# A change to a kernel

A Trainium2 kernel in Tile. Each change is traced through the code before it is run; then its result is given, and at the end why.

## The inputs

From the reference program:

~~~python
D_MODEL = 1024
BATCH = 1
SEQ = 256
DEPTH = 1
GRID_W = 64
CTX_LEN = 256
HEAD_DIM = 64
ATT_HEADS = 8
ATT_KV_HEADS = 2
ATT_GROUPS = ATT_HEADS // ATT_KV_HEADS
ATT_DIM = ATT_HEADS * HEAD_DIM
KV_DIM = ATT_KV_HEADS * HEAD_DIM
WINDOW = 128
BLOCK = 128
ROPE_BASE = 10000.0
ATT_SCALE = HEAD_DIM ** -0.5
NEG_INF = -1e30
RWKV_HEADS = 8
RWKV_DIM = RWKV_HEADS * HEAD_DIM
DECAY_LORA = 64
ICL_LORA = 64
GATE_LORA = 128
GN_EPS = 64e-5
N_EXPERTS = 32
TOP_K = 4
D_EXPERT = D_MODEL
SWIGLU_LIMIT = 7.0
SWIGLU_ALPHA = 1.702
MOE_BLOCK = 128
RMS_EPS = 1e-6
ATT_COLS = ATT_DIM + 2 * KV_DIM
RWKV_SIZES = (RWKV_DIM, RWKV_DIM, RWKV_DIM, DECAY_LORA, DECAY_LORA, ICL_LORA, ICL_LORA, GATE_LORA)
RWKV_COLS = sum(RWKV_SIZES)
RWKV_OFFSETS = tuple(int(o) for o in np.cumsum(RWKV_SIZES)[:-1])
GATE_COLS = 2 * D_MODEL
PROJ_COLS = ATT_COLS + RWKV_COLS + GATE_COLS
F32 = jnp.float32
kernel_name = 'hybrid_gqa_rwkv7_moe_diffusion_layer'
~~~

The reference program's inputs, by name, type and shape:

~~~text
x: float32 [1, 256, 1024]
c: float32 [1, 1024]
ctx: float32 [1, 256, 1024]
c_ctx: float32 [1024]
w_ada: float32 [1, 1024, 6144]
b_ada: float32 [1, 6144]
g_pre_mix: float32 [1, 1024]
g_post_mix: float32 [1, 1024]
g_pre_ffn: float32 [1, 1024]
g_post_ffn: float32 [1, 1024]
w_in: float32 [1, 1024, 4736]
b_in: float32 [1, 4736]
mu_prev: float32 [1, 1920]
mu_next: float32 [1, 1920]
att_sinks: float32 [1, 8]
w0_f: float32 [1, 512]
w0_b: float32 [1, 512]
w2_f: float32 [1, 64, 512]
w2_b: float32 [1, 64, 512]
a0_f: float32 [1, 512]
a0_b: float32 [1, 512]
a2_f: float32 [1, 64, 512]
a2_b: float32 [1, 64, 512]
g2: float32 [1, 128, 512]
k_k: float32 [1, 512]
k_a: float32 [1, 512]
r_k: float32 [1, 8, 64]
ln_x_w: float32 [1, 512]
ln_x_b: float32 [1, 512]
w_up_att: float32 [1, 512, 1024]
w_up_rwkv: float32 [1, 512, 1024]
w_out: float32 [1, 1024, 1024]
w_router: float32 [1, 1024, 32]
b_router: float32 [1, 32]
w_gate_up: float32 [1, 32, 1024, 2048]
b_gate_up: float32 [1, 32, 2048]
w_down: float32 [1, 32, 1024, 1024]
b_down: float32 [1, 32, 1024]
~~~

## The kernel

This version passes the check below. Parts that the changes do not touch are left out, as marked.

~~~python
import math
from contextlib import ExitStack
import concourse.bass as bass
import concourse.tile as tile
from concourse import mybir
from concourse._compat import with_exitstack
F32 = mybir.dt.float32
I32 = mybir.dt.int32
AF = mybir.ActivationFunctionType
ALU = mybir.AluOpType
PSUM = bass.MemoryType.PSUM
AX = mybir.AxisListType
D = 1024
T = 256
NE = 32
# ... lines 16 to 22 left out
SLOT = 64
SPILL = True
K0, WL, AL, R0, V0, GL, KA, VA, Q0, G0 = 0, 4, 5, 6, 10, 14, 15, 16, 17, 22
NT_IN = 38
_PC = {}
def _layout():
    o = 0
    for name, n in (("c", 16), ("bada", 16), ("gpre", 8), ("rb", 15), ("mup", 15), ("mun", 15),
                    ("qb", 4), ("kb", 1), ("w0", 8), ("a0", 8), ("kk", 4), ("ka", 4), ("rk", 4),
                    ("lnw", 4), ("lnb", 4), ("gb", 16)):
# ... lines 33 to 35 left out
NPC = _layout()
CO = {}
def _clayout():
    o = 0
    for name, n in (("bones", 128), ("cen", 128), ("rot", 128), ("cos", 256), ("sin", 256),
                    ("am0", 128), ("am1", 128), ("sm0", 128), ("sm1", 128), ("scan", 512)):
# ... lines 42 to 48 stand in the diff
NCO = _clayout()
@with_exitstack
def kernel_body(ctx: ExitStack, tc: tile.TileContext, A, out, dbg=None, stop=None):
    nc = tc.nc
    PE, V, S, G = nc.tensor, nc.vector, nc.scalar, nc.gpsimd
    dma = nc.sync.dma_start
    def mm(o, lhsT, rhs, start=True, stop=True):
        PE.matmul(o, lhsT, rhs, start=start, stop=stop)
    def show(name, ap):
        if dbg is not None and name in dbg:
            dma(dbg[name], ap)
    psum = ctx.enter_context(tc.tile_pool(name="psum", bufs=1, space=PSUM))
    heap = ctx.enter_context(tc.tile_pool(name="heap", bufs=1))
    work = ctx.enter_context(tc.tile_pool(name="work", bufs=1))
    keep = ctx.enter_context(tc.tile_pool(name="keep", bufs=1))
    dram = ctx.enter_context(tc.tile_pool(name="dram", bufs=1, space=bass.MemoryType.DRAM))
    banks = {"pm": 4, "pf": 2, "pa": 2}
    works = {"wz": 4, "we": 5}
    def view(t, shape, p0=0):
        n = 1
        for d in shape[1:]:
            n *= d
        v = t[p0:p0 + shape[0], 0:n]
        if len(shape) == 3:
            v = v.rearrange("p (a b) -> p a b", b=shape[2])
        elif len(shape) == 4:
            v = v.rearrange("p (a b c) -> p a b c", b=shape[2], c=shape[3])
        return v
    def bank(tag, shape=(128, 512)):
        return view(psum.tile([128, 512], F32, tag=tag, name=tag, bufs=banks[tag]), shape)
    def U(slot, name, shape=(128, 2048)):
        return view(heap.tile([128, 2048], F32, tag="u" + slot, name=name), shape)
    def W(tag, name, shape):
        return view(work.tile([128, 520], F32, tag=tag, name=name, bufs=works[tag]), shape)
    def small(name, n, bufs=2):
        return work.tile([128, n], F32, tag=name, name=name, bufs=bufs)
    cst2 = keep.tile([128, NCO - 2048], F32, name="cst2")
    pc = keep.tile([128, NPC], F32, name="pc")
    dma(pc, A["pcol"])
    dma(cst2, A["cst"][:, 2048:])
    xin = []
    for i in range(2):
        t = U(("a3", "a4")[i], "xin", (128, 2, D))
# ... lines 92 to 101 stand in the diff
        t = cst
        if o >= 2048:
            t, o = cst2, o - 2048
        return t[:, o + a:o + (n if b is None else b)]
    def P(name, i=0, n=None):
        o, m = _PC[name]
        return pc[:, o + i:o + i + (1 if n is None else n)]
    ident = C("ident")
    silu = keep.tile([128, 8, 2], F32, name="silu")
    cT = keep.tile([128, 8, 32], F32, name="cT")
    G.memset(cT, 0.0)
    cv = P("c", 0, 16).rearrange("p (k r) -> p k r", r=2)
    S.activation(silu, cv, AF.Tanh, scale=0.5)
    V.tensor_scalar(silu, silu, 1.0, 0.5, op0=ALU.add, op1=ALU.mult)
# ... lines 116 to 119 left out
        S.activation(junk, src, AF.Square, accum_out=ss)
# ... lines 121 to 124 left out
    hTs = [U(f"h{i}", f"hT{i}", (128, 4, 512)) for i in range(2)]
    def hT(k):
        return hTs[k // 4][:, k % 4, :]
    for i in range(4):
        rs = rms_scale(xin[i], "a5")
        V.tensor_scalar(xin[i], xin[i], rs, None, op0=ALU.mult)
    for k in range(8):
        tp = bank("pm", (128, 4, 128))
        for i in range(4):
            PE.transpose(tp[:, i, :], xin[i][:, k * 128:(k + 1) * 128], ident)
        if k % 2:
# ... lines 136 to 187 stand in the diff
    V.tensor_tensor(c0, P("mup", 0, 15), P("mun", 0, 15), op=ALU.add)
    V.tensor_scalar(c0, c0, -1.0, 1.0, op0=ALU.mult, op1=ALU.add)
    V.tensor_tensor(bc0, P("rb", 0, 15), c0, op=ALU.mult)
    V.tensor_scalar(hw0, P("w0", 0, 8), 0.5, None, op0=ALU.mult)
    V.tensor_scalar(ha0, P("a0", 0, 8), 0.5, None, op0=ALU.mult)
    V.tensor_scalar(hka, P("ka", 0, 4), 0.5, None, op0=ALU.mult)
    V.tensor_scalar(oka, P("ka", 0, 4), -0.5, 1.0, op0=ALU.mult, op1=ALU.add)
    V.tensor_scalar(nkkc, P("kk", 0, 4), -1.0, None, op0=ALU.mult)
    V.tensor_scalar(qb8, P("qb", 0, 4), ATT_SCALE, None, op0=ALU.mult)
    hgb = keep.tile([128, 16], F32, name="hgb")
    V.tensor_scalar(hgb, P("gb", 0, 16), 0.5, None, op0=ALU.mult)
    sinks = keep.tile([128, 8], F32, name="sinks")
    dma(sinks, A["sinks"].partition_broadcast(128))
    bvr = keep.tile([128, 128], F32, name="bvr")
    dma(bvr, A["bv"].partition_broadcast(128))
# ... lines 203 to 209 stand in the diff
        u = W("wz", "zu", (128, 512))
        psv = ps.rearrange("p (s t) -> p s t", t=256)
        uv = u[:, 0:n].rearrange("p (s t) -> p s t", t=256)
        S.activation(zp[:, 0:ns, 1:257], psv, AF.Identity, bias=P("rb", ti))
        S.activation(uv, psv, AF.Identity, bias=bc0[:, ti:ti + 1], scale=c0[:, ti:ti + 1])
        V.scalar_tensor_tensor(uv, zp[:, 0:ns, 0:256], P("mup", ti), uv, op0=ALU.mult, op1=ALU.add)
        V.scalar_tensor_tensor(dst.rearrange("p (s t) -> p s t", t=256), zp[:, 0:ns, 2:258], P("mun", ti), uv,
                               op0=ALU.mult, op1=ALU.add)
    kf, nkk = U("a3", "kf", (128, 4, 512)), U("a4", "nkk", (128, 4, 512))
    misc = U("a2", "thal", (128, 4, 512))
    th, al, gl = misc[:, 0], misc[:, 1], misc[:, 2, 0:256]
    rks = U("a5", "rks", (128, 2, 4, 256))
    rf, ksum = rks[:, 0], rks[:, 1]
# ... lines 223 to 241 stand in the diff
    bkt0 = [U(f"b{d}", f"bkt0{d}", (128, 8, 4, 64)) for d in range(2)]
    dr_ch = dram.tile([2, 4, 128, 4, 448], F32, name="drch")
    dr_m = [dram.tile([2, 64, 8, 4, 64], F32, name=f"dm{s}") for s in range(2)]
    nfeat = [0]
    def chunks(t):
        return t.rearrange("p (c t) -> p c t", t=64)
    def feat(j, d):
        dp = slice(d * 64, d * 64 + 64)
# ... lines 250 to 256 left out
        ps = bank("pm")
        mm(ps, lora[dp, 0, j * 128:(j + 1) * 128], th[dp])
        tm = U("t0", "tm", (128, 4, 512))
        ld, cb, ti, kfac = (tm[:, q] for q in range(4))
        S.activation(ld, ps, AF.Tanh, scale=0.5, bias=hw0[:, d * 4 + j:d * 4 + j + 1])
# ... lines 262 to 270 left out
        S.activation(Ei, chunks(cb), AF.Exp, scale=-1.0)
# ... lines 272 to 277 left out
        ps = bank("pm")
        mm(ps, lora[dp, 1, j * 128:(j + 1) * 128], al[dp])
        S.activation(ti, ps, AF.Tanh, scale=0.5, bias=ha0[:, d * 4 + j:d * 4 + j + 1])
        S.activation(kfac, ti, AF.Identity, scale=hka[:, j:j + 1], bias=oka[:, j:j + 1])
# ... lines 282 to 296 left out
        for par in range(2):
            pr = slice(par * 64, par * 64 + 64)
# ... lines 299 to 318 left out
        for par in range(2):
            dma(dr_m[1][d, :, 2 * j + par], xt[0:64, :, par * 128:par * 128 + 64])
        for par in range(2):
            pr = slice(par * 64, par * 64 + 64)
# ... lines 323 to 332 left out
        ps = bank("pm", (128, 256))
# ... lines 334 to 336 left out
    qT = view(qkv[:, 0:1024], (128, 4, 256))
    kT = qkv[:, 1024:1536]
    vt = view(qkv[:, 1536:2048], (128, 4, 128))
    def rope(raw, dst):
        ps = bank("pf", (128, 256))
# ... lines 342 to 345 left out
        V.tensor_tensor(dst, dst, t, op=ALU.add)
    def att_keys():
        ps = proj(KA, 512)
        kraw = W("wz", "kraw", (128, 512))
        S.activation(kraw, ps, AF.Identity, bias=P("kb"))
        rope(kraw[:, 0:256], kT[:, 0:256])
        G.tensor_copy(kT[:, 256:512], kraw[:, 256:512])
    def att_values():
        w = load_in(VA)
        ps = bank("pf", (128, 4, 128))
        for i in range(4):
            for k in range(8):
                mm(ps[:, i, :], hT(k)[:, i * 128:(i + 1) * 128], w[:, k, :], k == 0, k == 7)
        V.tensor_tensor(vt, ps, bvr.unsqueeze(1).to_broadcast([128, 4, 128]), op=ALU.add)
    def att_queries(j):
        ps = proj(Q0 + j, 256)
        qraw = W("wz", "qraw", (128, 256))
        S.activation(qraw, ps, AF.Identity, bias=qb8[:, j:j + 1], scale=ATT_SCALE)
        rope(qraw, qT[:, j, :])
    def gate_low():
        shifted(GL, 256, gl)
        S.activation(gl, gl, AF.Tanh, scale=0.5)
        V.tensor_scalar(gl, gl, 0.5, 0.5, op0=ALU.mult, op1=ALU.add)
# ... lines 369 to 371 left out
    shifted(R0 + 1, 256, rf[:, 1])
    feat(0, 1)
    shifted(V0 + 1, 512, vf[:, 1])
    feat(1, 0)
    shifted(R0 + 2, 256, rf[:, 2])
    feat(1, 1)
    shifted(V0 + 2, 512, vf[:, 2])
    feat(2, 0)
    shifted(R0 + 3, 256, rf[:, 3])
    feat(2, 1)
    shifted(V0 + 3, 512, vf[:, 3])
# ... lines 383 to 388 stand in the diff
        mm(ps, lora[:, 2, j * 128:(j + 1) * 128], gl)
        S.activation(ggate[:, j, :], ps, AF.Copy)
    for par in range(2):
        G.tensor_copy(LCl[:, :, par:8:2, :].rearrange("p d j c -> p j d c"), LCP[par * 64:par * 64 + 64])
    def token_values(s, slot):
        cb0 = 4 - 4 * s
        xu = U(slot, f"xu{s}", (128, 8, 4, 64))
        for c2 in range(2):
            ps = bank("pm", (128, 4, 128))
            for j in range(4):
                PE.transpose(ps[:, j, :], vf[:, j, (cb0 + 2 * c2) * 64:(cb0 + 2 * c2 + 2) * 64], ident)
# ... lines 400 to 403 left out
    def inverse(s, slots):
        t1 = U(slots[0], "Mu").rearrange("l (m s t) -> l m s t", m=2, t=32)
# ... lines 406 to 428 left out
    def join(s, dx, slots):
# ... lines 430 to 434 left out
        for d in range(2):
# ... lines 436 to 438 left out
            l0, r0 = d * 64 + d * 32, d * 32
# ... lines 440 to 458 left out
    rows = [slice(0, 64), slice(64, 128)]
    yb = U("a4", "yb", (128, 2, 4, T))
    yT, attT = yb[:, 0], yb[:, 1]
    seen = set()
    def chain_step(s, i, fac, xu, Tt, nxt, first, last):
        cb0 = 4 - 4 * s
        cs = (i, 3 - i)
        x0 = [xu[0:64, :, c, :] for c in cs]
# ... lines 467 to 475 left out
        ex = [None, None]
# ... lines 477 to 497 left out
        def write():
            tile_n, cols_n = nxt
            for d in range(2):
                dst = tile_n[0:64, :, cols_n[d], :]
# ... lines 502 to 509 left out
        if s == 1:
            yp = bank("pm", (128, 2, 4, 64))
            for d in range(2):
                for h in range(8):
                    j, par = divmod(h, 2)
                    pr = rows[par]
                    _, _, rside, r = fac(d, h)
# ... lines 517 to 538 left out
    def fac1(ct):
        def f(d, h):
            j, par = divmod(h, 2)
# ... lines 542 to 553 left out
    for j in range(4):
        ps = bank("pm", (128, 256))
        mm(ps, C("cen"), yT[:, j])
        cen = W("we", "cen", (128, 256))
        S.activation(cen, ps, AF.Copy)
        sq = W("we", "gsq", (128, 256))
        V.tensor_tensor(sq, cen, cen, op=ALU.mult)
        ps2 = bank("pm", (128, 256))
        mm(ps2, C("bones"), sq)
        V.tensor_scalar(sq, ps2, 1.0 / 64, GN_EPS, op0=ALU.mult, op1=ALU.add)
        S.activation(sq, sq, AF.Sqrt)
        V.reciprocal(sq, sq)
        V.scalar_tensor_tensor(cen, cen, P("lnw", j), sq, op0=ALU.mult, op1=ALU.mult)
# ... lines 567 to 617 stand in the diff
        sg = U(("a6", "a1")[b], f"sg{b}", (128, 8, 256))
        for i in range(8):
            ps = proj(G0 + 8 * b + i, 256)
            S.activation(sg[:, i], ps, AF.Tanh, bias=hgb[:, 8 * b + i:8 * b + i + 1], scale=0.5)
            G.tensor_scalar(sg[:, i], sg[:, i], 0.5, 0.5, op0=ALU.mult, op1=ALU.add)
        gates.append(sg)
    wu = [U(("w0", "w1", "h0", "h1")[i], f"wu{i}", (128, 2, 1024)) for i in range(4)]
    for i in range(4):
        dma(wu[i], A["wup"][:, 2 * i:2 * i + 2])
    mg_t = U("a2", "merged", (128, 8, 256))
    for b in range(2):
        src = (attT, yT)[b]
        for t in range(8):
            ps = bank("pf", (128, 256))
            for k in range(4):
                mm(ps, wu[2 * b + k // 2][:, k % 2, t * 128:(t + 1) * 128], src[:, k], k == 0, k == 3)
            if b == 0:
                V.tensor_tensor(mg_t[:, t], ps, gates[0][:, t], op=ALU.mult)
            else:
# ... lines 637 to 674 stand in the diff
    x2t = U("q0", "x2", (128, 2, D))
    dma(x2t, A["xc"][0:T].rearrange("(i p) d -> p i d", p=128))
    hft = U("a3", "hf", (128, 2, D))
    x2 = [x2t[:, i] for i in range(2)]
    hf = [hft[:, i] for i in range(2)]
    for i in range(2):
        mx = [bank("pm") for _ in range(2)]
        ss = small("ssm", 2)
        for h in range(2):
            for k in range(8):
                mm(mx[h], mg_t[:, k, i * 128:(i + 1) * 128], wo[k // 2][:, k % 2, h * 512:(h + 1) * 512], k == 0, k == 7)
            S.activation(W("wz", "mj", (128, 512)), mx[h], AF.Square, accum_out=ss[:, h:h + 1])
# ... lines 687 to 689 left out
        V.reciprocal(ss[:, 0:1], ss[:, 0:1])
        for h in range(2):
            hs = slice(h * 512, h * 512 + 512)
            t = W("wz", "mx", (128, 512))
            V.scalar_tensor_tensor(t, mx[h], ss[:, 0:1], Gm[:, hs], op0=ALU.mult, op1=ALU.mult)
            V.tensor_tensor(x2[i][:, hs], x2[i][:, hs], t, op=ALU.add)
        rs = rms_scale(x2[i], "a5")
        V.scalar_tensor_tensor(hf[i], x2[i], rs, Af, op0=ALU.mult, op1=ALU.mult)
        V.tensor_tensor(hf[i], hf[i], Sf, op=ALU.add)
# ... lines 699 to 712 stand in the diff
            for k in range(4):
                PE.transpose(ps[:, k, :], hf[i][:, (4 * q + k) * 128:(4 * q + k + 1) * 128], ident)
            S.activation(hfT[i][:, 4 * q:4 * q + 4], ps, AF.Copy)
# ... lines 716 to 739 stand in the diff
            mm(ps, ones, mask[:, 0], True, False)
        mm(ps, C("tri"), mask[:, i], i == 0, True)
        V.scalar_tensor_tensor(posm[:, i], ps, 1.0, mask[:, i], op0=ALU.add, op1=ALU.mult)
        V.tensor_scalar(posm[:, i], posm[:, i], -1.0, None, op0=ALU.add)
# ... lines 744 to 754 stand in the diff
    dma(bgu, A["bgu"])
# ... lines 756 to 770 stand in the diff
        for i in range(2):
            o3, g3 = (t[:, i].rearrange("p (n s) -> p n s", s=SLOT) for t in (oh, og))
            pm = posm[:, i, e:e + n]
            if base:
                pb = small("pb", 4)
                V.tensor_scalar(pb[:, 0:n], pm, -float(base), None, op0=ALU.add)
                pm = pb[:, 0:n]
            V.tensor_tensor(o3, iota.unsqueeze(1).to_broadcast([128, n, SLOT]),
                            pm.unsqueeze(2).to_broadcast([128, n, SLOT]), op=ALU.is_equal)
            G.tensor_tensor(g3, o3, gate[:, i, e:e + n].unsqueeze(2).to_broadcast([128, n, SLOT]), op=ALU.mult)
        return oh, og
    def gather(oh, n, dst):
        w = n * SLOT
        per = 512 // w
        for k0 in range(0, 8, per):
            ps = bank("pa", (128, per, w))
            for k in range(per):
# ... lines 788 to 794 stand in the diff
                for h in range(2):
                    c = m * 1024 + h * 512
                    mm(gu[m][h * 64:h * 64 + 64], xT[:, k], wg[k][:, c:c + 512], k == 0, k == 7)
        gus = [W("wz", f"gus{m}", (128, 512)) for m in range(2)]
        S.activation(gus[0], gu[0], AF.Copy)
        V.tensor_copy(gus[1], gu[1])
        fT = []
        for m in range(2):
            ps = bank("pf", (128, 4, 128))
            for b in range(4):
                PE.transpose(ps[:, b, :], gus[m][:, b * 128:(b + 1) * 128], ident)
            t = W("wz", f"f{m}", (128, 8, 64))
            V.tensor_tensor(t, ps.rearrange("p b (h s) -> p (b h) s", h=2),
                            bgu[:, m, e].unsqueeze(2).to_broadcast([128, 8, 64]), op=ALU.add)
            fT.append(t)
        g, u = fT
        V.tensor_scalar(g, g, LIMIT, None, op0=ALU.min)
        V.tensor_scalar(u, u, LIMIT, -LIMIT, op0=ALU.min, op1=ALU.max)
        sg = W("wz", "sgm", (128, 8, 64))
        S.activation(sg, g, AF.Tanh, scale=0.5 * ALPHA)
# ... lines 815 to 820 stand in the diff
                k = hh * 4 + b
                for n in range(2):
                    ro = (n ^ par) * 64
                    mm(dn[ro:ro + 64], hT[:, b, hh], wd[k // 2][:, k % 2, n * 512:(n + 1) * 512],
                       b == 0 and hh == 0, b == 3 and hh == 1)
        pr = slice(par * 64, par * 64 + 64)
        for n in range(2):
            ro = (n ^ par) * 64
            S.activation(yt[n][pr], dn[ro:ro + 64], AF.Copy, scale=0.5)
    def combine(og, cols, rows, yt, W):
        ps = bank("pf", (128, 2, 128))
        for i in range(2):
            PE.transpose(ps[0:rows, i], og[:, i, cols], ident)
        gt = W("wz", "gt", (128, 2, 128))
        S.activation(gt[0:rows], ps[0:rows], AF.Copy)
        for i in range(2):
            for n in range(2):
# ... lines 838 to 863 stand in the diff
        if r == 0:
# ... lines 865 to 896 stand in the diff
        V.tensor_tensor(y[:, i], y[:, i], x2t[:, i], op=ALU.add)
        dma(out[i * 128:(i + 1) * 128, :], y[:, i])
def pack(inputs):
    import numpy as np
    f = np.float32
    g = {k: np.asarray(v) for k, v in inputs.items()}
    def cols(v):
        return np.asarray(v).reshape(-1, 128).T
# ... lines 905 to 922 left out
    parts = {
        "c": np.stack([cols(g["c"][0]), cols(g["c_ctx"])], -1).reshape(128, 16),
        "bada": cols(g["b_ada"][0][:2048]),
        "gpre": cols(g["g_pre_mix"][0]),
        "rb": bt[:, 0:15], "mup": cols(g["mu_prev"][0][rwt]), "mun": cols(g["mu_next"][0][rwt]),
        "qb": bt[:, Q0:Q0 + 4], "kb": bt[:, KA:KA + 1],
        "w0": np.concatenate([cols(g["w0_f"][0]), cols(g["w0_b"][0])], 1),
        "a0": np.concatenate([cols(g["a0_f"][0]), cols(g["a0_b"][0])], 1),
        "kk": cols(g["k_k"][0]), "ka": cols(g["k_a"][0]), "rk": cols(g["r_k"][0].reshape(-1)),
        "lnw": cols(g["ln_x_w"][0]), "lnb": cols(g["ln_x_b"][0]),
        "gb": bt[:, G0:G0 + 16],
    }
    pcol = np.zeros((128, NPC), f)
# ... lines 936 to 942 stand in the diff
    def put(name, v):
        a, n = CO[name]
        cst[:, a:a + n] = v
    i = np.arange(128)
    put("ident", np.eye(128))
    blk = (i[:, None] // 64 == i[None, :] // 64)
    put("bones", blk)
    put("cen", np.eye(128) - blk / 64.0)
    rot = np.zeros((128, 128), f)
# ... lines 952 to 962 left out
    put("cos", np.cos(ang.astype(f)))
    put("sin", np.sin(ang.astype(f)))
    put("am0", np.where(i[None, :] <= i[:, None], 0.0, -1e30))
    put("am1", np.where(i[None, :] >= i[:, None], 0.0, -1e30))
    s64, t64 = (i % 64)[:, None], (i % 64)[None, :]
    incl = (i >= 64)[None, :]
    put("sm0", np.where(incl, s64 <= t64, s64 < t64))
# ... lines 970 to 978 stand in the diff
    wur = g["w_up_rwkv"][0].reshape(4, 128, 1024)
    o["wup"] = np.concatenate([wua, wur], 0).transpose(1, 0, 2)
    o["wout"] = g["w_out"][0].reshape(8, 128, 1024).transpose(1, 0, 2)
    o["wr"] = g["w_router"][0].reshape(8, 128, 32).transpose(1, 0, 2)
    o["br"] = g["b_router"][0].reshape(1, 32)
    wgu = g["w_gate_up"][0].reshape(32, 8, 128, 1024, 2)
    o["wgu"] = np.ascontiguousarray(wgu.transpose(0, 1, 2, 4, 3)).reshape(32, 8, 128, 2048)
    o["wdn"] = np.ascontiguousarray(g["w_down"][0].reshape(32, 4, 2, 128, 1024).transpose(0, 1, 3, 2, 4))
    bgu = g["b_gate_up"][0].reshape(32, 2, 4, 128, 2)
    o["bgu"] = bgu.transpose(3, 4, 0, 2, 1).reshape(128, 2, 32, 8)
    o["bdn"] = g["b_down"][0]
# ... lines 990 to 1003 left out
~~~

## The check

Each version is built for the chip and then run in the instruction-level simulator with its race detector on. The run must end, and the outputs must be finite and agree with the reference within bounds. A version can fail by a data race, a semaphore race, a deadlock, NaN or inf, wrong values, a read of memory that it has not written, or a refusal by the build. The simulator fills memory that was never written with NaN and refuses most reads of bytes that still belong to an earlier tile. Tile gives a tile its slot at its first write; tiles of one tag take their slots in the order in which the code first writes them, while other ready work may be reordered; a deadlock over slots is found when the kernel is built.

## Change 1, to the kernel above

~~~diff
--- before.py
+++ after.py
@@ -42,7 +42,7 @@
         CO[name] = (o, n)
         o += n
     o = 2048
-    for name, n in (("ident", 128), ("tri", 128)):
+    for name, n in (("ident", 128), ("tri", 128), ("one", 2)):
         CO[name] = (o, n)
         o += n
     return o
@@ -92,10 +92,11 @@
         dma(t, A["xc"][i * 256:(i + 1) * 256].rearrange("(i p) d -> p i d", p=128))
         xin += [t[:, 0, :], t[:, 1, :]]
     wa = []
-    for k in range(8):
-        w = U(("s0", "s1", "b0", "b1", "x0", "x1", "j0", "j1")[k], "wa")
-        dma(w, A["wada"][k * 128:(k + 1) * 128, 0:2048])
+    for i in range(8):
+        w = U(("x0", "x1", "j0", "j1", "s0", "s1", "b0", "b1")[i], "wa")
         wa.append(w)
+        if i < 4:
+            dma(w, A["wada1"][0, i])
     cst = U("c", "cst")
     def C(name, a=0, b=None):
         o, n = CO[name]
@@ -136,52 +137,66 @@
             S.activation(hT(k), tp.rearrange("p a b -> p (a b)"), AF.Copy)
         else:
             V.tensor_copy(hT(k), tp.rearrange("p a b -> p (a b)"))
-    mrow = bank("pf")
-    for k in range(8):
-        for j in range(4):
-            mm(mrow[32 * j:32 * j + 32], cT[:, k, :], wa[k][:, j * 512:(j + 1) * 512], k == 0, k == 7)
-    mrs = W("wz", "mrs", (128, 512))
-    V.tensor_copy(mrs, mrow)
-    mtp = bank("pf", (128, 4, 128))
-    for b in range(4):
-        PE.transpose(mtp[:, b, :], mrs[:, b * 128:(b + 1) * 128], ident)
-    mod = keep.tile([128, 4, 4, 2], F32, name="mod")
-    V.tensor_tensor(mod, mtp.rearrange("p b (j r) -> p j b r", r=32)[:, :, :, 0:2],
-                    P("bada", 0, 16).rearrange("p (j b) -> p j b", b=4).unsqueeze(3).to_broadcast([128, 4, 4, 2]),
-                    op=ALU.add)
-    gb = P("gpre", 0, 8).rearrange("p (j b) -> p j b", b=4).unsqueeze(3).to_broadcast([128, 2, 4, 2])
-    V.scalar_tensor_tensor(mod[:, 2:4], mod[:, 2:4], 1.0, gb, op0=ALU.add, op1=ALU.mult)
-    for k in range(8):
-        for r in range(2):
-            dst = hT(k)[:, r * 256:(r + 1) * 256]
-            sc = mod[:, 2 + k // 4, k % 4, r:r + 1]
-            sh = mod[:, k // 4, k % 4, r:r + 1]
-            if r == 0:
-                S.activation(dst, dst, AF.Identity, bias=sh, scale=sc)
-            else:
-                V.tensor_scalar(dst, dst, sc, sh, op0=ALU.mult, op1=ALU.add)
+    mod = keep.tile([128, 2, 2, 4, 2], F32, name="mod")
+    def modulation(hf):
+        mrow = bank("pa")
+        for kk in range(4):
+            for kp in range(2):
+                for j in range(2):
+                    r0 = 64 * kp + 32 * j
+                    mm(mrow[r0:r0 + 32], cT[:, 2 * kk + kp, :],
+                       wa[4 * hf + kk][:, kp * 1024 + j * 512:kp * 1024 + j * 512 + 512], kk == 0, kk == 3)
+        mrs = W("wz", "mrs", (128, 512))
+        V.tensor_copy(mrs, mrow)
+        mtp = bank("pa", (128, 4, 128))
+        for b in range(4):
+            PE.transpose(mtp[:, b, :], mrs[:, b * 128:(b + 1) * 128], ident)
+        m5 = mtp.rearrange("p b (q j r) -> p q j b r", q=2, r=32)[:, :, :, :, 0:2]
+        ba = P("bada", 0, 16).rearrange("p (j h b) -> p j h b", h=2, b=4)[:, :, hf]
+        md = mod[:, :, hf]
+        V.tensor_tensor(md, m5[:, 0], ba.unsqueeze(3).to_broadcast([128, 2, 4, 2]), op=ALU.add)
+        V.tensor_tensor(md, m5[:, 1], md, op=ALU.add)
+        gb = P("gpre", 4 * hf, 4).unsqueeze(2).to_broadcast([128, 4, 2])
+        V.scalar_tensor_tensor(mod[:, 1, hf], mod[:, 1, hf], 1.0, gb, op0=ALU.add, op1=ALU.mult)
+        for b in range(4):
+            for r in range(2):
+                dst = hT(4 * hf + b)[:, r * 256:(r + 1) * 256]
+                sc, sh = mod[:, 1, hf, b, r:r + 1], mod[:, 0, hf, b, r:r + 1]
+                if r == 0:
+                    S.activation(dst, dst, AF.Identity, bias=sh, scale=sc)
+                else:
+                    V.tensor_scalar(dst, dst, sc, sh, op0=ALU.mult, op1=ALU.add)
+    pairs = {}
+    def load_in(ti):
+        p = ti // 2
+        if p not in pairs:
+            n = len(pairs)
+            pairs[p] = U(("w0", "w1", "t0")[n if n < 3 else (n - 3) % 2], "win", (128, 2, 1024))
+            dma(pairs[p], A["win"][p].rearrange("p a k c -> p a (k c)"))
+        return pairs[p][:, ti % 2].rearrange("p (k c) -> p k c", c=128)
+    def proj(ti, n, tag="pf", ps=None, ks=range(8)):
+        w = load_in(ti)
+        if ps is None:
+            ps = bank(tag, (128, n))
+        for k in ks:
+            mm(ps, w[:, k, :], hT(k)[:, 0:n], k == 0, k == 7)
+        return ps
+    for ti in range(0, 6, 2):
+        load_in(ti)
+    for i in range(4, 8):
+        dma(wa[i], A["wada1"][1, i - 4])
+    dma(cst, A["cst"][:, 0:2048])
+    lora = U("a1", "lora", (128, 3, 512))
+    dma(lora, A["lora"])
+    modulation(0)
+    first = [proj(ti, 512, "pf" if ti < 2 else "pm", ks=range(4)) for ti in range(6)]
+    modulation(1)
     for i in range(2):
         show(f"hT{i}", hTs[i])
     if stop == "hT":
         return
-    pairs = {}
-    def load_in(ti):
-        p = ti // 2
-        if p not in pairs:
-            pairs[p] = U(f"w{len(pairs) % 2}", "win", (128, 2, 1024))
-            dma(pairs[p], A["win"][p].rearrange("p a k c -> p a (k c)"))
-        return pairs[p][:, ti % 2].rearrange("p (k c) -> p k c", c=128)
-    def proj(ti, n):
-        w = load_in(ti)
-        ps = bank("pf", (128, n))
-        for k in range(8):
-            mm(ps, w[:, k, :], hT(k)[:, 0:n], k == 0, k == 7)
-        return ps
-    load_in(K0)
-    dma(cst, A["cst"][:, 0:2048])
-    lora = U("a1", "lora", (128, 3, 512))
-    load_in(K0 + 2)
-    dma(lora, A["lora"])
+    for ti in range(6):
+        proj(ti, 512, ps=first[ti], ks=range(4, 8))
     dpc = keep.tile([128, 64], F32, name="dpc")
     c0, bc0, hw0, ha0, hka, oka = (dpc[:, a:b] for a, b in ((0, 15), (15, 30), (30, 38), (38, 46), (46, 50), (50, 54)))
     nkkc, qb8 = dpc[:, 54:58], dpc[:, 58:62]
@@ -203,7 +218,7 @@
     ones = keep.tile([128, 128], F32, name="ones")
     G.memset(ones, 1.0)
     def shifted(ti, n, dst):
-        ps = proj(ti, n)
+        ps = first[ti] if ti < 6 else proj(ti, n)
         ns = n // 256
         zp = W("wz", "zp", (128, 2, 258))
         G.memset(zp[:, 0:ns, 0:258:257], 0.0)
@@ -223,19 +238,40 @@
     vf = U("a6", "vf", (128, 4, 512))
     for j in range(4):
         shifted(K0 + j, 512, kf[:, j])
+    shifted(WL, 512, th)
+    shifted(AL, 512, al)
     for j in range(4):
         sq = W("wz", "sq", (128, 512))
         S.activation(sq, kf[:, j], AF.Square, scale=P("kk", j))
         ps = bank("pm")
         mm(ps, C("bones"), sq)
         S.activation(nkk[:, j], ps, AF.Sqrt)
-    shifted(WL, 512, th)
-    shifted(AL, 512, al)
     S.activation(th, th, AF.Tanh)
     for j in range(4):
         V.tensor_scalar(nkk[:, j], nkk[:, j], 1e-12, None, op0=ALU.max)
         V.reciprocal(nkk[:, j], nkk[:, j])
         V.scalar_tensor_tensor(nkk[:, j], kf[:, j], nkkc[:, j:j + 1], nkk[:, j], op0=ALU.mult, op1=ALU.mult)
+    dr_mod = dram.tile([4, 1024], F32, name="drmod")
+    nb = 0
+    for b in range(2):
+        acc = U(("s0", "q0")[b], "acc")
+        for k in range(8):
+            w = U(("b0", "b1", "x0", "x1", "j0", "j1")[nb % 6], "wb")
+            nb += 1
+            dma(w, A["wada2"][b, k])
+            if k == 0:
+                V.tensor_scalar(acc, w, cT[:, k, 0:1], None, op0=ALU.mult)
+            else:
+                V.scalar_tensor_tensor(acc, w, cT[:, k, 0:1], acc, op0=ALU.mult, op1=ALU.add)
+        mbg = [W("we", "mbg", (128, 512)) for _ in range(2)]
+        for i in range(2):
+            dma(mbg[i], A["mrow"][b, i])
+        ps = bank("pa")
+        for j in range(4):
+            mm(ps[32 * j:32 * j + 32], ones[:, 0:32], acc[:, j * 512:(j + 1) * 512])
+        V.tensor_tensor(mbg[0], ps, mbg[0], op=ALU.add)
+        V.scalar_tensor_tensor(mbg[0], mbg[0], C("one", b, b + 1), mbg[1], op0=ALU.add, op1=ALU.mult)
+        dma(dr_mod[2 * b:2 * b + 2].rearrange("a (h n) -> (a h) n", n=512), mbg[0][0:128:32])
     LCP = keep.tile([128, 4, 2, 8], F32, name="LCP")
     LCl = keep.tile([64, 2, 8, 8], F32, name="LCl")
     sc0 = [U(f"s{d}", f"sc0{d}", (128, 8, 4, 64)) for d in range(2)]
@@ -383,6 +419,10 @@
     feat(3, 0)
     gate_low()
     feat(3, 1)
+    att_keys()
+    att_values()
+    for j in range(4):
+        att_queries(j)
     bonv, ggate = ksum, rf
     for j in range(4):
         ps = bank("pm", (128, 256))
@@ -567,51 +607,40 @@
         V.scalar_tensor_tensor(cen, cen, P("lnb", j), bonv[:, j], op0=ALU.add, op1=ALU.add)
         V.tensor_tensor(yT[:, j], cen, ggate[:, j], op=ALU.mult)
     show("rwkT", yT)
-    att_keys()
-    att_values()
-    for j in range(4):
-        att_queries(j)
     unit = 0
     for qt in range(2):
-        ao = W("wz", "ao", (128, 4, 2, 64))
-        for g in range(2):
-            pr = rows[g]
-            mc = slice(128, 256) if qt == 0 else slice(0, 128)
-            for jp in range(2):
-                pb = U(("a1", "a2")[unit % 2], "prob")
-                unit += 1
-                pt = view(pb[:, 0:1024], (128, 2, 512))
-                pT = view(pb[:, 1024:2048], (128, 2, 4, 128))
-                st4 = small("st4", 8, 2)
-                nmx, rsum, es = st4[:, 0:2], st4[:, 2:4], st4[:, 4:6]
-                sk = sinks[:, g * 4 + jp * 2:g * 4 + jp * 2 + 2]
-                for jj in range(2):
-                    ps = bank("pa")
-                    mm(ps, qT[pr, jp * 2 + jj, qt * 128:qt * 128 + 128], kT[pr])
-                    V.tensor_tensor(ps[:, mc], ps[:, mc], C(f"am{qt}"), op=ALU.add)
-                    V.tensor_reduce(nmx[:, jj:jj + 1], ps, AX.X, ALU.max)
-                    V.tensor_scalar(nmx[:, jj:jj + 1], nmx[:, jj:jj + 1], sk[:, jj:jj + 1], -1.0,
-                                    op0=ALU.max, op1=ALU.mult)
-                    S.activation(pt[:, jj], ps, AF.Exp, bias=nmx[:, jj:jj + 1], accum_out=rsum[:, jj:jj + 1])
-                V.tensor_tensor(es, sk, nmx, op=ALU.add)
-                S.activation(es, es, AF.Exp)
-                V.tensor_tensor(rsum, rsum, es, op=ALU.add)
-                V.reciprocal(rsum, rsum)
-                for jj in range(2):
-                    ps = bank("pa", (128, 4, 128))
-                    for kc in range(4):
-                        PE.transpose(ps[:, kc, :], pt[:, jj, kc * 128:(kc + 1) * 128], ident)
-                    S.activation(pT[:, jj], ps, AF.Copy)
-                ps = bank("pa", (128, 2, 64))
-                for jj in range(2):
-                    for kc in range(4):
-                        mm(ps[:, jj], pT[:, jj, kc], vt[:, kc, pr], kc == 0, kc == 3)
-                for jj in range(2):
-                    V.tensor_scalar(ao[:, jp * 2 + jj, g], ps[:, jj], rsum[:, jj:jj + 1], None, op0=ALU.mult)
-        ps = bank("pa", (128, 4, 128))
+        mc = slice(128, 256) if qt == 0 else slice(0, 128)
+        qs = slice(qt * 128, qt * 128 + 128)
         for j in range(4):
-            PE.transpose(ps[:, j, :], ao[:, j].rearrange("p g v -> p (g v)"), ident)
-        V.tensor_copy(attT[:, :, qt * 128:qt * 128 + 128], ps)
+            pb = U(("a1", "a2")[unit % 2], "prob")
+            unit += 1
+            pt = view(pb[:, 0:1024], (128, 2, 512))
+            pT = view(pb[:, 1024:2048], (128, 2, 4, 128))
+            st4 = small("st4", 8, 2)
+            nmx, rsum, es = st4[:, 0:2], st4[:, 2:4], st4[:, 4:6]
+            sk = sinks[:, j:8:4]
+            for g in range(2):
+                ps = bank("pa")
+                mm(ps, qT[rows[g], j, qs], kT[rows[g]])
+                V.tensor_tensor(ps[:, mc], ps[:, mc], C(f"am{qt}"), op=ALU.add)
+                V.tensor_reduce(nmx[:, g:g + 1], ps, AX.X, ALU.max)
+                V.tensor_scalar(nmx[:, g:g + 1], nmx[:, g:g + 1], sk[:, g:g + 1], -1.0, op0=ALU.max, op1=ALU.mult)
+                S.activation(pt[:, g], ps, AF.Exp, bias=nmx[:, g:g + 1], accum_out=rsum[:, g:g + 1])
+            V.tensor_tensor(es, sk, nmx, op=ALU.add)
+            S.activation(es, es, AF.Exp)
+            V.tensor_tensor(rsum, rsum, es, op=ALU.add)
+            V.reciprocal(rsum, rsum)
+            for g in range(2):
+                G.tensor_scalar(pt[:, g], pt[:, g], rsum[:, g:g + 1], None, op0=ALU.mult)
+                ps = bank("pa", (128, 4, 128))
+                for kc in range(4):
+                    PE.transpose(ps[:, kc, :], pt[:, g, kc * 128:(kc + 1) * 128], ident)
+                S.activation(pT[:, g], ps, AF.Copy)
+            ps = bank("pa", (128, 128))
+            for kc in range(4):
+                for g in range(2):
+                    mm(ps[rows[g]], vt[:, kc, rows[g]], pT[:, g, kc], kc == 0, kc == 3)
+            S.activation(attT[:, j, qs], ps, AF.Copy)
     show("attT", attT)
     gates = []
     for b in range(2):
@@ -637,38 +666,11 @@
                 tt = W("wz", "mt", (128, 256))
                 V.tensor_tensor(tt, ps, gates[1][:, t], op=ALU.mult)
                 G.tensor_tensor(mg_t[:, t], mg_t[:, t], tt, op=ALU.add)
-    dr_g = dram.tile([1, 1024], F32, name="drg")
+    mods = [U(f"s{i}", f"mods{i}", (128, 2, 1024)) for i in range(2)]
+    for i in range(3):
+        dma(mods[i // 2][:, i % 2], dr_mod[i:i + 1].partition_broadcast(128))
+    Gm, Sf, Af = mods[0][:, 0], mods[0][:, 1], mods[1][:, 0]
     dr_x2 = dram.tile([T, D], F32, name="drx2")
-    acc = [U(f"s{b}", f"acc{b}") for b in range(2)]
-    nb = 0
-    for b in range(2):
-        G.memset(acc[b], 0.0)
-        dma(acc[b][0:1], A["bada2"][b:b + 1])
-        for k in range(8):
-            w = U(("q0", "t0")[nb % 2], "wb")
-            nb += 1
-            dma(w, A["wada"][k * 128:(k + 1) * 128, 2048 * (b + 1):2048 * (b + 2)])
-            V.scalar_tensor_tensor(acc[b], w, cT[:, k, 0:1], acc[b], op0=ALU.mult, op1=ALU.add)
-    grow = U("q0", "grow", (128, 2, 1024))
-    for i in range(2):
-        dma(grow[:, i], A["grow"][i:i + 1].partition_broadcast(128))
-    gfr = work.tile([1, 1024], F32, tag="gfr", name="gfr", bufs=1)
-    dma(gfr, A["grow"][2:3])
-    Gm, Sf, Af = acc[0][:, 0:1024], acc[0][:, 1024:2048], acc[1][:, 0:1024]
-    for n in range(8):
-        a = acc[n // 4][:, (n % 4) * 512:(n % 4 + 1) * 512]
-        hs = slice((n % 2) * 512, (n % 2 + 1) * 512)
-        ps = bank("pa")
-        mm(ps, ones, a)
-        if n < 2:
-            V.tensor_tensor(a, ps, grow[:, 0, hs], op=ALU.mult)
-        elif n < 4:
-            S.activation(a, ps, AF.Copy)
-        elif n < 6:
-            V.scalar_tensor_tensor(a, ps, 1.0, grow[:, 1, hs], op0=ALU.add, op1=ALU.mult)
-        else:
-            V.tensor_tensor(gfr[:, hs], ps[0:1], gfr[:, hs], op=ALU.mult)
-    dma(dr_g, gfr)
     wo = [U(("j0", "w0", "w1", "x0")[i], f"wo{i}", (128, 2, 1024)) for i in range(4)]
     for i in range(4):
         dma(wo[i], A["wout"][:, 2 * i:2 * i + 2])
@@ -699,14 +701,28 @@
     for i in range(2):
         dma(dr_x2[i * 128:(i + 1) * 128], x2[i])
     show("hf", hft)
+    wring = ["j1", "x1", "b0", "b1", "c", "a6", "h0", "h1", "a1", "a4", "j0", "w0", "w1", "x0", "a2", "q0", "t0"]
+    nw = [0]
+    wtiles = {}
+    def load_weights(e, t0, t1):
+        if e >= NE:
+            return
+        for t in range(t0, t1):
+            slot = wring[nw[0] % len(wring)]
+            nw[0] += 1
+            w = U(slot, "wx", (128, 2, 1024) if t >= 8 else (128, 2048))
+            dma(w, A["wgu"][e, t] if t < 8 else A["wdn"][e, t - 8])
+            wtiles[e, t] = w
+    load_weights(0, 0, 12)
     wr = W("we", "wr", (128, 8, NE))
     dma(wr, A["wr"])
     brr = small("brr", NE, 1)
     dma(brr, A["br"].partition_broadcast(128))
-    hfTt = U("t0", "hfT", (128, 2, 8, 128)) if False else U("t0", "hfT")
+    hfTt = U("t0", "hfT")
     hfT = [view(hfTt[:, i * 1024:(i + 1) * 1024], (128, 8, 128)) for i in range(2)]
     rt = keep.tile([128, 2, 4, NE], F32, name="rt")
     posm, mask, gate = rt[:, :, 0], rt[:, :, 1], rt[:, :, 2]
+    lg = small("lg", 2 * NE, 1).rearrange("p (i e) -> p i e", i=2)
     for i in range(2):
         for q in range(2):
             ps = bank("pm", (128, 4, 128))
@@ -716,24 +732,16 @@
         ps = bank("pm", (128, NE))
         for k in range(8):
             mm(ps, hfT[i][:, k], wr[:, k], k == 0, k == 7)
-        lg = small("lg", NE)
-        V.tensor_tensor(lg, ps, brr, op=ALU.add)
+        V.tensor_tensor(lg[:, i], ps, brr, op=ALU.add)
         m8 = small("m8", 8)
-        V.max(m8, lg)
+        V.max(m8, lg[:, i])
         m4 = small("m4", 8)
         V.memset(m4, -3.0e38)
         V.tensor_copy(m4[:, 0:4], m8[:, 0:4])
         rep = small("rep", NE)
-        V.match_replace(rep, m4, lg, -3.0e38)
-        V.tensor_tensor(mask[:, i], rep, lg, op=ALU.not_equal)
-        nm = small("nm", 2)
-        V.tensor_scalar(nm[:, 0:1], m8[:, 0:1], -1.0, None, op0=ALU.mult)
-        ex = small("exr", NE)
-        S.activation(ex, lg, AF.Exp, bias=nm[:, 0:1])
-        V.tensor_tensor(ex, ex, mask[:, i], op=ALU.mult)
-        V.tensor_reduce(nm[:, 1:2], ex, AX.X, ALU.add)
-        V.reciprocal(nm[:, 1:2], nm[:, 1:2])
-        V.tensor_scalar(gate[:, i], ex, nm[:, 1:2], None, op0=ALU.mult)
+        V.match_replace(rep, m4, lg[:, i], -3.0e38)
+        V.tensor_tensor(mask[:, i], rep, lg[:, i], op=ALU.not_equal)
+        V.tensor_scalar(lg[:, i], lg[:, i], m8[:, 0:1], None, op0=ALU.subtract)
     for i in range(2):
         ps = bank("pm", (128, NE))
         if i == 1:
@@ -744,11 +752,18 @@
     ps = bank("pm", (32, NE))
     for i in range(2):
         mm(ps[0:1], ones[:, 0:1], mask[:, i], i == 0, i == 1)
+    gs = small("gs", 2, 1)
+    S.activation(lg, lg, AF.Exp)
+    V.tensor_tensor(lg, lg, mask, op=ALU.mult)
+    V.tensor_reduce(gs, lg, AX.X, ALU.add)
+    V.reciprocal(gs, gs)
+    V.tensor_tensor(gate, lg, gs.unsqueeze(2).to_broadcast([128, 2, NE]), op=ALU.mult)
     cnt = keep.tile([1, NE], I32, name="cnt")
     V.tensor_copy(cnt, ps[0:1])
     show("rt", rt[:, :, 0:3])
     if stop == "router":
         return
+    load_weights(1, 0, 5)
     iota = keep.tile([128, SLOT], F32, name="iota")
     G.iota(iota, pattern=[[1, SLOT]], base=0, channel_multiplier=0, allow_small_or_imprecise_dtypes=True)
     bgu = W("we", "bgu", (128, 2, NE, 8))
@@ -756,15 +771,16 @@
     bdn = U("s0", "bdn", (32, D))
     dma(bdn, A["bdn"])
     y = U("a5", "y", (128, 2, D))
-    for i in range(2):
-        ps = bank("pf", (32, 128))
-        PE.transpose(ps, gate[:, i], ident)
-        gT = W("wz", "gT", (32, 128))
-        V.tensor_copy(gT, ps)
-        for h in range(2):
-            ps = bank("pa")
-            mm(ps, gT, bdn[:, h * 512:(h + 1) * 512])
-            V.tensor_copy(y[:, i, h * 512:(h + 1) * 512], ps)
+    def start_y():
+        for i in range(2):
+            ps = bank("pf", (32, 128))
+            PE.transpose(ps, gate[:, i], ident)
+            gT = W("wz", "gT", (32, 128))
+            V.tensor_copy(gT, ps)
+            for h in range(2):
+                ps = bank("pa")
+                mm(ps, gT, bdn[:, h * 512:(h + 1) * 512])
+                V.tensor_copy(y[:, i, h * 512:(h + 1) * 512], ps)
     def one_hot(e, n, base):
         tg = (lambda a: W("we", a, (128, 2, n * SLOT))) if n > 1 else (lambda a: view(small(a, 128, 1), (128, 2, 64)))
         oh, og = tg(f"oh{n}"), tg(f"og{n}")
@@ -788,7 +804,7 @@
                 for i in range(2):
                     mm(ps[:, k, :], hf[i][:, (k0 + k) * 128:(k0 + k + 1) * 128], oh[:, i], i == 0, i == 1)
             S.activation(dst[:, k0:k0 + per], ps, AF.Copy)
-    def ffn(e, wg, wd, xT, yt, par, W):
+    def ffn_up(e, wg, xT, W):
         gu = [bank("pm"), bank("pm")]
         for k in range(8):
             for m in range(2):
@@ -815,6 +831,8 @@
         V.scalar_tensor_tensor(sg, sg, 1.0, g, op0=ALU.add, op1=ALU.mult)
         hT = W("wz", "hT", (128, 4, 2, 64))
         V.scalar_tensor_tensor(hT.rearrange("p b h s -> p (b h) s"), u, 1.0, sg, op0=ALU.add, op1=ALU.mult)
+        return hT
+    def ffn_down(wd, hT, yt, par):
         dn = bank("pa")
         for b in range(4):
             for hh in range(2):
@@ -838,26 +856,33 @@
                 ps = bank("pa")
                 mm(ps, gt[0:rows, i], yt[n][0:rows])
                 V.tensor_tensor(y[:, i, n * 512:(n + 1) * 512], ps, y[:, i, n * 512:(n + 1) * 512], op=ALU.add)
-    scr = U("s0", "scr", (128, 4, 512))
-    scr4 = work.tile([128, 512], F32, tag="scr4", name="scr4", bufs=1)
-    place = {"gus0": 0, "sgm": 0, "y10": 0, "gus1": 1, "hT": 1, "f0": 2, "y11": 2, "f1": 3, "gt": 3, "x1": 4}
+    scr4 = [work.tile([128, 512], F32, tag=f"scr{i}", name=f"scr{i}", bufs=1) for i in range(2)]
+    place = {"gus0": 0, "sgm": 0, "y10": 0, "gus1": 1, "f0": 2, "y11": 2, "f1": 3, "gt": 3, "x1": 4, "hT": 5}
+    dr_h = dram.tile([2, 128, 512], F32, name="drh")
     def SW(tag, name, shape):
-        return view(scr[:, place[name]] if place[name] < 4 else scr4, shape)
-    wring = ["j1", "x1", "b0", "b1", "c", "a6", "h0", "h1", "a1", "a4", "j0", "w0", "w1", "x0", "a2", "q0", "t0"]
-    nw = [0]
-    wtiles = {}
-    def load_weights(e, t0, t1):
-        if e >= NE:
-            return
-        for t in range(t0, t1):
-            slot = wring[nw[0] % len(wring)]
-            nw[0] += 1
-            w = U(slot, "wx", (128, 2, 1024) if t >= 8 else (128, 2048))
-            dma(w, A["wgu"][e, t] if t < 8 else A["wdn"][e, t - 8])
-            wtiles[e, t] = w
+        return view(scr[:, place[name]] if place[name] < 4 else scr4[place[name] - 4], shape)
+    def spill_up(e, wg, b):
+        with tc.If(cvs[e] > b * SLOT):
+            if b < 3:
+                spill_up(e, wg, b + 1)
+            o1, _ = one_hot(e, 1, b * SLOT)
+            x1 = SW("", "x1", (128, 8, 64))
+            gather(o1, 1, x1)
+            hT = ffn_up(e, wg, x1, SW)
+            if b > 1:
+                dma(dr_h[b - 2], hT.rearrange("p b h s -> p (b h s)"))
+    def spill_down(e, wd, b):
+        with tc.If(cvs[e] > b * SLOT):
+            _, g1 = one_hot(e, 1, b * SLOT)
+            hT = SW("", "hT", (128, 4, 2, 64))
+            if b > 1:
+                dma(hT.rearrange("p b h s -> p (b h s)"), dr_h[b - 2])
+            y1 = [SW("", f"y1{n}", (128, 512)) for n in range(2)]
+            ffn_down(wd, hT, y1, 0)
+            combine(g1, slice(0, 64), 64, y1, SW)
+            if b < 3:
+                spill_down(e, wd, b + 1)
     cvs = nc.values_load_multi_w_load_instructions(cnt[0:1, 0:NE], min_val=0, max_val=T)[1]
-    ahead = len(wring) - 12
-    load_weights(0, 0, 12)
     xT = None
     for e in range(NE):
         q, r = divmod(e, 4)
@@ -865,32 +890,29 @@
             oh, og = one_hot(e, 4, 0)
             xT = U("s1", "xT", (128, 8, 256))
             gather(oh, 4, xT)
-        load_weights(e + 1, 0, ahead)
         wg = [wtiles[e, t] for t in range(8)]
         wd = [wtiles[e, t] for t in range(8, 12)]
         par = e % 2
         if par == 0:
             yt = [W("we", "yt", (128, 512)) for _ in range(2)]
-        ffn(e, wg, wd, xT[:, :, r * 64:r * 64 + 64], yt, par, W)
+        hT = ffn_up(e, wg, xT[:, :, r * 64:r * 64 + 64], W)
+        if e == 0:
+            start_y()
+            scr = U("s0", "scr", (128, 4, 512))
+        if SPILL:
+            spill_up(e, wg, 1)
+        load_weights(e + 1, 5, 12)
+        load_weights(e + 2, 0, 1)
+        ffn_down(wd, hT, yt, par)
         if par == 1:
             combine(og, slice((r - 1) * 64, (r + 1) * 64), 128, yt, W)
         if SPILL:
-            def spill(b):
-                with tc.If(cvs[e] > b * SLOT):
-                    o1, g1 = one_hot(e, 1, b * SLOT)
-                    x1 = SW("", "x1", (128, 8, 64))
-                    gather(o1, 1, x1)
-                    y1 = [SW("", f"y1{n}", (128, 512)) for n in range(2)]
-                    ffn(e, wg, wd, x1, y1, 0, SW)
-                    combine(g1, slice(0, 64), 64, y1, SW)
-                    if b < 3:
-                        spill(b + 1)
-            spill(1)
-        load_weights(e + 1, ahead, 12)
+            spill_down(e, wd, 1)
+        load_weights(e + 2, 1, 5)
     x2t = U("b0", "x2b", (128, 2, D))
     dma(x2t, dr_x2.rearrange("(i p) d -> p i d", p=128))
     Gf = U("b1", "Gf", (128, D))
-    dma(Gf, dr_g.partition_broadcast(128))
+    dma(Gf, dr_mod[3:4].partition_broadcast(128))
     for i in range(2):
         rs = rms_scale(y[:, i], "a3")
         V.scalar_tensor_tensor(y[:, i], y[:, i], rs, Gf, op0=ALU.mult, op1=ALU.mult)
@@ -936,7 +958,9 @@
     for k, (a, n) in _PC.items():
         pcol[:, a:a + n] = parts[k]
     o["pcol"] = pcol
-    o["wada"] = g["w_ada"][0]
+    wa = g["w_ada"][0]
+    o["wada1"] = wa[:, :2048].reshape(4, 2, 128, 2, 2, 512).transpose(4, 0, 2, 1, 3, 5).reshape(2, 4, 128, 2048)
+    o["wada2"] = wa[:, 2048:].reshape(8, 128, 2, 2048).transpose(2, 0, 1, 3)
     o["lora"] = np.stack([np.concatenate([g["w2_f"][0], g["w2_b"][0]], 0),
                           np.concatenate([g["a2_f"][0], g["a2_b"][0]], 0), g["g2"][0]], 1)
     cst = np.zeros((128, NCO), f)
@@ -970,9 +994,17 @@
     put("sm1", np.where(incl, s64 >= t64, s64 > t64))
     put("tri", i[:, None] < i[None, :])
     put("scan", np.broadcast_to((np.arange(512) % 64 != 0), (128, 512)))
+    one = np.zeros((128, 2), f)
+    one[[0, 32], 1] = 1.0
+    put("one", one)
     o["cst"] = cst
-    o["bada2"] = g["b_ada"][0][2048:].reshape(2, 2048)
-    o["grow"] = np.stack([g["g_post_mix"][0], g["g_pre_ffn"][0], g["g_post_ffn"][0]])
+    mr = np.zeros((2, 2, 128, 512), f)
+    bb = g["b_ada"][0][2048:].reshape(2, 4, 512)
+    gg = np.stack([g["g_post_mix"][0], np.ones(1024, f), g["g_pre_ffn"][0], g["g_post_ffn"][0]]).reshape(2, 4, 512)
+    for j in range(4):
+        mr[:, 0, 32 * j] = bb[:, j]
+        mr[:, 1, 32 * j] = gg[:, j]
+    o["mrow"] = mr
     o["sinks"] = g["att_sinks"][0][[0, 1, 2, 3, 4, 5, 6, 7]].reshape(1, 8)
     o["bv"] = b_in[640:768].reshape(1, 128)
     wua = g["w_up_att"][0][qperm].reshape(4, 128, 1024)
~~~

### Trace

1. Hunks in order.
 - `_clayout`: adds `one`, 2 columns, in `cst2`.
 - `wa`: slots reordered; x0, x1, j0, j1 load at once from `wada1`, the rest later.
 - Modulation: two halves on tag `pa`; `mod` is [128,2,2,4,2]; `load_in` gains slot t0; `proj` takes tag, bank and k range; six banks stay open in `first`.
 - `shifted`: uses `first[ti]`; WL and AL move ahead of the `sq` loop.
 - New `acc`/`wb`/`mbg` block writes `dr_mod`, replacing the late block.
 - Attention projections move after `feat(3, 1)`; the attention core loops over j, and output goes to `attT` without a transpose.
 - `mods` reload from `dr_mod`; `load_weights` moves earlier; router softmax is batched; `ffn` splits into `ffn_up` and `ffn_down`; spill splits, with DMAs to `dr_h`.
 - `pack`: `wada1`, `wada2`, `mrow`, `one`.

2. `wada1` layout. Columns `reshape(4, 2, 128, 2, 2, 512)` are (kk, kp, p, j, h, c); `transpose(4, 0, 2, 1, 3, 5)` gives (h, kk, p, kp, j, c). The rhs `kp * 1024 + j * 512` of `wa[4*hf+kk]` matches, with stationary `cT[:, 2 * kk + kp, :]`. Do interleaved groups share zero bits? `r0 = 64*kp + 32*j` takes 0, 32, 64, 96, one quadrant each. The Trainium skill's PSUM page clears bits per bank and quadrant, so the four groups are independent.

3. After the transposes, free index (q j r) with r=32; `m5[:, 0]` is p,j,b,r for kp=0 and `m5[:, 1]` for kp=1, and they are summed with one PSUM input each time. `bada` column j*8+h*4+b equals the 128-block of column j*1024+h*512+b*128. Scale is j=1, plus 1, times `gpre` column 4*hf+b. Closed by `sc, sh = mod[:, 1, hf, ...], mod[:, 0, hf, ...]`.

4. Do the held banks starve anything? `first` takes pf twice (ti 0, 1) and pm four times (ti 2 to 5): all of pf and pm. `modulation(1)` uses only `pa`, two banks, both free after `modulation(0)`. The second halves reuse `ps=first[ti]` with start only at k==0, already past, so they accumulate. The next pm request, in the `sq` loop, follows `shifted(WL...)` (ti 4) and `shifted(AL...)` (ti 5), which read the last pm banks. That is what the move of those two lines buys. No cycle.

5. Input weight slots. n=0,1,2 take w0, w1, t0; then (n-3)%2. In the printed order: pair 3 (R0) w0, 5 (V0) w1, 4 w0, 6 w1, 7 (GL, KA) w0, 8 (VA, Q0) w1, 9 w0, 10 w1, 11 (G0) w0. KA=15 shares pair 7 with GL=14, so it is still the live tile. t0 is read only by ti 4 and 5, before `feat` writes `tm` there.

6. The `acc` block. `wada2[b,k]` is [128,2048]; `acc` sums w times `cT[:, k, 0:1]`, starting with `tensor_scalar` at k==0, so nothing unwritten is read. Slots s0, b0, b1, x0, x1, j0, j1 held `wa`, whose readers precede. `ones` is memset before. Each `mm` puts 32 equal rows in one quadrant, so rows 0, 32, 64, 96 hold the four 512-wide segments. `mr` is zero elsewhere, hence finite.
 b=0: `one` column 0 is zero; result (x+bias)*g_post_mix for j 0,1 and times ones for j 2,3. b=1: rows 0 and 32 get the +1 with g_pre_ffn; 64 and 96 get g_post_ffn with none. This agrees with the removed n<2, n<4, n<6, else cases.

7. `dma(dr_mod[2*b:2*b+2]..., mbg[0][0:128:32])`: is the partition step legal? The one-row step rule of the Trainium skill's SBUF page is for compute engines; for DMA, the DMA page objects to partition steps in non-leading dims, and this one is in dim 0. Shapes are 4 by 512 on both sides. Rows 0 to 3 are Gm, Sf, Af, Gf, and readers take `i:i+1` for 0..2 and `3:4`. Consistent.

8. Moved attention projections. `qkv` is made before them in left-out lines; its slot and the slots passed to `inverse`, `join` and `token_values` are also left out, so a slot clash with the chain cannot be judged from the print. If `qkv` is in q0, `acc` of b=1 precedes and is finished by its `mm`.

9. Attention core. `sinks[:, j:8:4]` is columns j, j+4, equal to the former g*4+jp*2+jj. `G.tensor_scalar` touches SBUF only. `mm(ps[rows[g]], vt[:, kc, rows[g]], pT[:, g, kc])` contracts 128 keys and gives 64 value rows by 128 queries at partitions 64g. The two groups interleave, but in separate quadrants. `attT` partition g*64+v is what the old transpose gave. Score matmuls for g 0 and 1 use different row tiles, but each gets its own `pa` bank.

10. Router. `mask` is taken from `lg[:, i]` before the subtract of m8[:,0:1]; exp then has arguments at most 0. `tensor_reduce` over X gives [128,2]. `ps` for the counts is not reassigned before `V.tensor_copy(cnt, ps[0:1])`. `.rearrange` on a tile has a precedent in `dr_x2.rearrange`, and `.unsqueeze` in `bvr.unsqueeze(1)`.

11. Ring of 17. Expert 0 takes indices 0..11 (j1..w0); expert 1 t0..4 takes 12..16 (w1, x0, a2, q0, t0), issued after the `hfT` (t0) and x2 (q0) readers. e=0: (1,5..11) is indices 17..23, slots 0..6, expert 0's gate-up tiles 0..6, read by `ffn_up` and `spill_up` already traced. (2,0) is slot 7, its tile 7. After `spill_down`, (2,1..4) is slots 8..11, its down tiles. e=1: indices 29..36 take slots 12..16, 0, 1, 2, expert 1's tiles 0..7; then 3..6, its 8..11. e=30 completes expert 31; e=31 returns at once. Does the early expert 0 load hit cst in `c`? Later constants are `tri` and `ident`, both in `cst2`.

12. `hT = ffn_up(...)` rebinds the earlier function `hT`. `proj` and `att_values` call it only before the expert loop, so nothing breaks. `scr` is assigned at e==0 before `spill_up`.

13. Tag wz (4): gus0, gus1, f0, f1, sgm, hT; hT is held to `ffn_down`, with only `gT` twice in between, and three slots are free by then. Tag we (5): bgu, oh4, og4, two yt; unchanged. s0: mods, bdn, scr in code order, each finished before the next.

14. Spill. `spill_up` recurses first: blocks 3, 2, 1. Blocks 3 and 2 store `hT` to `dr_h[1]`, `dr_h[0]`; block 1 stays in `scr4[1]`, used by no other name. `spill_down` runs block 1 from it, then reloads 2, 3. Conditions match, so each read follows its write. The new element is a DMA inside `tc.If`; Tile generates its waits, and no printed line makes a cycle. `y` is written by `start_y` before the first `combine`.

15. Space: two scr tiles replace one (+2 KiB), `gfr` (4 KiB) goes, `cst2` grows 8 bytes. The total falls.

16. Weighing: no definite fault. The riskiest new access is the conditional `dr_h` store and reload, closed by the paired `if b > 1` under equal conditions. The residual doubts are the builder's handling of a DMA in an If and the unseen `qkv` slot. The forecast is a pass.

Verdict before the run: it passes the check (chance of passing: 77 in 100).

### Result

The version passed the check.

## Why change 1 passed

A near version deadlocked:

~~~text
DeadlockException: Deadlock detected!
Tile win_513 (needed by I-514, InstDMACopy from kernel.py::175) is waiting for a slot of tag 'uw0' of pool 'heap' (bufs=1); all of that tag's slots are held by win_495.
Tile win_885 (needed by I-886, InstDMACopy from kernel.py::175) is waiting for a slot of tag 'uw1' of pool 'heap' (bufs=1); all of that tag's slots are held by win_789.
Tile wu2_3115 (needed by I-3119, InstDMACopy from kernel.py::655) is waiting for a slot of tag 'uh0' of pool 'heap' (bufs=1); all of that tag's slots are held by hT0_96.
[cut]
~~~

From that version to this one:

~~~diff
--- before.py
+++ after.py
@@ -171,6 +171,6 @@
         p = ti // 2
         if p not in pairs:
-            slots = ("w0", "w1", "t0") if p < 3 else ("w0", "w1")
-            pairs[p] = U(slots[p if p < 3 else (p - 3) % 2], "win", (128, 2, 1024))
+            n = len(pairs)
+            pairs[p] = U(("w0", "w1", "t0")[n if n < 3 else (n - 3) % 2], "win", (128, 2, 1024))
             dma(pairs[p], A["win"][p].rearrange("p a k c -> p a (k c)"))
         return pairs[p][:, ti % 2].rearrange("p (k c) -> p k c", c=128)
@@ -239,4 +239,6 @@
     for j in range(4):
         shifted(K0 + j, 512, kf[:, j])
+    shifted(WL, 512, th)
+    shifted(AL, 512, al)
     for j in range(4):
         sq = W("wz", "sq", (128, 512))
@@ -245,6 +247,4 @@
         mm(ps, C("bones"), sq)
         S.activation(nkk[:, j], ps, AF.Sqrt)
-    shifted(WL, 512, th)
-    shifted(AL, 512, al)
     S.activation(th, th, AF.Tanh)
     for j in range(4):
~~~

The easiest place to break was the pair of `win` slots. `shifted(R0 + 2, …)`, `shifted(V0 + 2, …)`, `shifted(R0 + 3, …)`, `shifted(V0 + 3, …)` alternate between pairs 4 and 6, so both must be resident together. Pairs 3 and 5 likely alternate likewise; the first reads of `R0` and `V0` stand in left-out lines.

The near version chose the slot from the pair number. `(p - 3) % 2` gives w0 to pairs 3 and 5 and w1 to pairs 4 and 6. Pair 6 then waits for pair 4 to be released, but pair 4 still has its `R0 + 3` read ahead. That projection's `pf` bank comes after the `V0 + 2` one, and tiles of one tag are first written in code order, so the wait closes a cycle. The message agrees: `win_513` waits for `uw0` held by `win_495`, and `win_885` for `uw1` held by `win_789`; likely pairs 5 on 3 and 6 on 4. The `wu2_3115` wait on `uh0` is likely downstream.

`n = len(pairs)` counts first uses instead: pair 3 w0, 5 w1, 4 w0, 6 w1. Interleaved pairs never share a slot. The earlier kernel was protected by `len(pairs) % 2`. The deciding rule comes from the code, the stated slot order and the message. No run with only one of the two edits, the slot choice or the move of `WL` and `AL`, is shown; that move touches no tile in `w0` or `w1`.

On a chip. No chip run of this version is shown, and a pass in the simulator leaves that open.

The trace in hindsight. The forecast was right. Step 5 decided it: "pair 3 (R0) w0, 5 (V0) w1, 4 w0, 6 w1" recounts correctly, though it tested only GL with KA for sharing and never said that 4 and 6 alternate. Step 4's "That is what the move of those two lines buys" is a guess: `K0 + 2` and `K0 + 3` have already freed two of four `pm` banks, and no printed wait names `pm`. Step 16 put the risk at `dr_h`, not the weight slots. Step 8 rested on left-out lines; the pass settles its slot clash and the builder's handling of a DMA in an `If`, for the simulator only.

To carry over. When a change alters how weight tiles map to single-buffer slots, list the tiles in first-use order with their last reads, and check that tiles whose reads interleave never share a slot; numeric index order is not use order.
